# Per-engine pass counters at the 16-query unit of the prompt attention loop

A Trainium2 kernel in raw Bass, reviewed for correctness before it was run.

## The reference

~~~python
import math, functools
import jax, jax.numpy as jnp
from jax import lax
import numpy as np
D_MODEL = 1024
BATCH = 1
SEQ = 1024
DEPTH = 1
DEC_BATCH = 8
DEC_SEQ = 1
PAST_LEN = 2048
PAGE_SIZE = 128
HEAD_DIM = 64
N_HEADS = D_MODEL // HEAD_DIM
N_KV_HEADS = 4
GROUP = N_HEADS // N_KV_HEADS
D_ATTN = N_HEADS * HEAD_DIM
D_KV = N_KV_HEADS * HEAD_DIM
D_RNN = D_MODEL
RNN_BLOCKS = 16
RNN_BLOCK = D_RNN // RNN_BLOCKS
RNN_CONV = 4
RG_C = 8.0
D_FF = ((8 * D_MODEL // 3 + 127) // 128) * 128
FFN_CONV = 3
META_TOKENS = 16
BLOCK = 128
EPS = 1e-6
SB_SCALE = 1.0 / math.sqrt(HEAD_DIM)
SB_BIAS_INIT = -8.0
D_IN = D_ATTN + 2 * D_KV + 2 * D_RNN + 2 * D_MODEL
SPLITS = (D_ATTN, D_ATTN + D_KV, D_ATTN + 2 * D_KV, D_ATTN + 2 * D_KV + D_RNN,
          D_ATTN + 2 * D_KV + 2 * D_RNN)
kernel_name = 'hybrid_stickbreak_rglru_convffn_step'
def rms_norm(x, g):
    xf = x.astype(jnp.float32)
    y = xf * lax.rsqrt(jnp.mean(xf * xf, axis=-1, keepdims=True) + EPS)
    return (y * g.astype(jnp.float32)).astype(x.dtype)
def causal_dwconv(u, buf, w, b):
    t = u.shape[1]
    ucat = jnp.concatenate([buf.astype(u.dtype), u], axis=1)
    out = b + sum(ucat[:, j:j + t] * w[j] for j in range(w.shape[0]))
    return out, ucat[:, t:]
def stick_breaking_weights(z, mask):
    log_keep = jnp.where(mask, jax.nn.log_sigmoid(-z), 0.0)
    later = jnp.concatenate([log_keep[..., 1:], jnp.zeros_like(log_keep[..., :1])], axis=-1)
    tail = lax.cumsum(later, axis=z.ndim - 1, reverse=True)
    return jnp.where(mask, jnp.exp(jax.nn.log_sigmoid(z) + tail), 0.0)
def attend_prompt(q, k, v, bias):
    b, t = q.shape[:2]
    pad = (-META_TOKENS) % BLOCK
    qp = jnp.pad(q, ((0, 0), (pad, 0), (0, 0), (0, 0), (0, 0)))
    kp = jnp.pad(k, ((0, 0), (pad, 0), (0, 0), (0, 0))).astype(jnp.float32)
    vp = jnp.pad(v, ((0, 0), (pad, 0), (0, 0), (0, 0))).astype(jnp.float32)
    tp = t + pad
    k_pos = jnp.arange(tp)
    k_valid = k_pos >= pad
    bias_f = bias.astype(jnp.float32)[None, :, :, None, None]
    def one_block(start):
        qb = lax.dynamic_slice_in_dim(qp, start, BLOCK, axis=1).astype(jnp.float32)
        q_pos = start + jnp.arange(BLOCK)
        mask = (k_pos[None, :] < q_pos[:, None]) & k_valid[None, :]
        z = jnp.einsum('bqhgd,bshd->bhgqs', qb, kp) * SB_SCALE + bias_f
        w = stick_breaking_weights(z, mask)
        return jnp.einsum('bhgqs,bshd->bqhgd', w, vp)
    out = lax.map(one_block, jnp.arange(tp // BLOCK) * BLOCK)
    out = jnp.moveaxis(out, 0, 1).reshape(b, tp, D_ATTN)
    return out[:, pad:].astype(q.dtype)
def attend_sample(q, k, v, bias, past_k, past_v):
    b, s = q.shape[:2]
    p = past_k.shape[1]
    qf = q.astype(jnp.float32) * SB_SCALE
    z = jnp.concatenate([
        jnp.einsum('bqhgd,bshd->bhgqs', qf, past_k.astype(jnp.float32)),
        jnp.einsum('bqhgd,bshd->bhgqs', qf, k.astype(jnp.float32))], axis=-1)
    z = z + bias.astype(jnp.float32)[None, :, :, None, None]
    q_pos = p + jnp.arange(s)
    k_pos = jnp.arange(p + s)
    mask = k_pos[None, :] < q_pos[:, None]
    w = stick_breaking_weights(z, mask)
    out = (jnp.einsum('bhgqs,bshd->bqhgd', w[..., :p], past_v.astype(jnp.float32))
           + jnp.einsum('bhgqs,bshd->bqhgd', w[..., p:], v.astype(jnp.float32)))
    return out.reshape(b, s, D_ATTN).astype(q.dtype)
def rg_lru(xc, h0, w_rgate, b_rgate, w_igate, b_igate, lam):
    b, t, _ = xc.shape
    xb = xc.reshape(b, t, RNN_BLOCKS, RNN_BLOCK)
    r = jax.nn.sigmoid(jnp.einsum('btnc,ncd->btnd', xb, w_rgate).reshape(b, t, D_RNN) + b_rgate).astype(jnp.float32)
    i = jax.nn.sigmoid(jnp.einsum('btnc,ncd->btnd', xb, w_igate).reshape(b, t, D_RNN) + b_igate).astype(jnp.float32)
    log_a = -RG_C * r * jax.nn.softplus(-lam.astype(jnp.float32))
    a = jnp.exp(log_a)
    u = jnp.sqrt(-jnp.expm1(2.0 * log_a)) * i * xc.astype(jnp.float32)
    def combine(lhs, rhs):
        al, bl = lhs
        ar, br = rhs
        return al * ar, ar * bl + br
    a_cum, b_cum = lax.associative_scan(combine, (a, u), axis=1)
    h = a_cum * h0.astype(jnp.float32)[:, None] + b_cum
    return h.astype(xc.dtype), h[:, -1].astype(xc.dtype)
def hybrid_layer(x, attend, rnn_h0, rnn_buf, ffn_buf, lw):
    (g_mix, w_in, sb_bias, w_rnn_conv, b_rnn_conv, w_rgate, b_rgate, w_igate, b_igate,
     rglru_lambda, w_out, g_ffn, w_up, w_ffn_conv, b_ffn_conv, w_down) = lw
    b, t, _ = x.shape
    n = rms_norm(x, g_mix)
    q, k, v, xr, gr, gates = jnp.split(n @ w_in, SPLITS, axis=-1)
    q = q.reshape(b, t, N_KV_HEADS, GROUP, HEAD_DIM)
    k = k.reshape(b, t, N_KV_HEADS, HEAD_DIM)
    v = v.reshape(b, t, N_KV_HEADS, HEAD_DIM)
    attn = attend(q, k, v, sb_bias.reshape(N_KV_HEADS, GROUP))
    xc, rnn_buf_new = causal_dwconv(xr, rnn_buf, w_rnn_conv, b_rnn_conv)
    hseq, h_last = rg_lru(xc, rnn_h0, w_rgate, b_rgate, w_igate, b_igate, rglru_lambda)
    rnn = hseq * jax.nn.gelu(gr)
    gate_a, gate_b = jnp.split(jax.nn.sigmoid(gates), 2, axis=-1)
    x = x + (gate_a * attn + gate_b * rnn) @ w_out
    up, ffn_buf_new = causal_dwconv(rms_norm(x, g_ffn) @ w_up, ffn_buf, w_ffn_conv, b_ffn_conv)
    ua, ub = jnp.split(up, 2, axis=-1)
    x = x + (jax.nn.gelu(ua) * ub) @ w_down
    return x, k, v, h_last, rnn_buf_new, ffn_buf_new
def setup_inputs(seed: int = 0) -> dict:
    key = jax.random.key(seed)
    ks = jax.random.split(key, 28)
    def nrm(k, shape, scale):
        return jax.random.normal(k, shape, jnp.float32) * scale
    n_pages = PAST_LEN // PAGE_SIZE
    n_phys = (DEC_BATCH * n_pages * 5) // 4
    page_table = jax.random.permutation(ks[4], n_phys)[:DEC_BATCH * n_pages].reshape(DEC_BATCH, n_pages).astype(jnp.int32)
    u = jax.random.uniform(ks[17], (DEPTH, D_RNN), jnp.float32, minval=0.9, maxval=0.999)
    a_base = u ** (1.0 / RG_C)
    lam = jnp.log(a_base) - jnp.log1p(-a_base)
    return {
        'x_prompt': nrm(ks[0], (BATCH, SEQ, D_MODEL), 1.0),
        'x_sample': nrm(ks[1], (DEC_BATCH, DEC_SEQ, D_MODEL), 1.0),
        'cache_k': nrm(ks[2], (DEPTH, n_phys, PAGE_SIZE, N_KV_HEADS, HEAD_DIM), 1.0),
        'cache_v': nrm(ks[3], (DEPTH, n_phys, PAGE_SIZE, N_KV_HEADS, HEAD_DIM), 1.0),
        'page_table': page_table,
        'state_rnn_h': nrm(ks[5], (DEPTH, DEC_BATCH, D_RNN), 0.5),
        'state_rnn_conv': nrm(ks[6], (DEPTH, DEC_BATCH, RNN_CONV - 1, D_RNN), 1.0),
        'state_ffn_conv': nrm(ks[7], (DEPTH, DEC_BATCH, FFN_CONV - 1, 2 * D_FF), 1.0),
        'meta_tokens': nrm(ks[8], (META_TOKENS, D_MODEL), 1.0),
        'g_mix': 1.0 + nrm(ks[9], (DEPTH, D_MODEL), 0.02),
        'w_in': nrm(ks[10], (DEPTH, D_MODEL, D_IN), D_MODEL ** -0.5),
        'sb_bias': SB_BIAS_INIT + nrm(ks[25], (DEPTH, N_HEADS), 0.1),
        'w_rnn_conv': nrm(ks[11], (DEPTH, RNN_CONV, D_RNN), RNN_CONV ** -0.5),
        'b_rnn_conv': nrm(ks[12], (DEPTH, D_RNN), 0.01),
        'w_rgate': nrm(ks[13], (DEPTH, RNN_BLOCKS, RNN_BLOCK, RNN_BLOCK), RNN_BLOCK ** -0.5),
        'b_rgate': nrm(ks[14], (DEPTH, D_RNN), 0.01),
        'w_igate': nrm(ks[15], (DEPTH, RNN_BLOCKS, RNN_BLOCK, RNN_BLOCK), RNN_BLOCK ** -0.5),
        'b_igate': nrm(ks[16], (DEPTH, D_RNN), 0.01),
        'rglru_lambda': lam,
        'w_out': nrm(ks[18], (DEPTH, D_MODEL, D_MODEL), D_MODEL ** -0.5),
        'g_ffn': 1.0 + nrm(ks[19], (DEPTH, D_MODEL), 0.02),
        'w_up': nrm(ks[20], (DEPTH, D_MODEL, 2 * D_FF), D_MODEL ** -0.5),
        'w_ffn_conv': nrm(ks[21], (DEPTH, FFN_CONV, 2 * D_FF), FFN_CONV ** -0.5),
        'b_ffn_conv': nrm(ks[22], (DEPTH, 2 * D_FF), 0.01),
        'w_down': nrm(ks[23], (DEPTH, D_FF, D_MODEL), D_FF ** -0.5),
        'g_final': 1.0 + nrm(ks[24], (D_MODEL,), 0.02),
    }
def reference(x_prompt, x_sample, cache_k, cache_v, page_table, state_rnn_h, state_rnn_conv,
              state_ffn_conv, meta_tokens, g_mix, w_in, sb_bias, w_rnn_conv, b_rnn_conv, w_rgate,
              b_rgate, w_igate, b_igate, rglru_lambda, w_out, g_ffn, w_up, w_ffn_conv, b_ffn_conv,
              w_down, g_final):
    dt = x_prompt.dtype
    b = x_prompt.shape[0]
    db = x_sample.shape[0]
    per_layer = (g_mix, w_in, sb_bias, w_rnn_conv, b_rnn_conv, w_rgate, b_rgate, w_igate, b_igate,
                 rglru_lambda, w_out, g_ffn, w_up, w_ffn_conv, b_ffn_conv, w_down)
    xp = jnp.concatenate([jnp.broadcast_to(meta_tokens[None].astype(dt), (b, META_TOKENS, D_MODEL)), x_prompt], axis=1)
    pk, pv, ph, prc, pfc = [], [], [], [], []
    for layer in range(DEPTH):
        lw = tuple(p[layer] for p in per_layer)
        xp, k, v, h, rb, fb = hybrid_layer(
            xp, attend_prompt, jnp.zeros((b, D_RNN), dt),
            jnp.zeros((b, RNN_CONV - 1, D_RNN), dt), jnp.zeros((b, FFN_CONV - 1, 2 * D_FF), dt), lw)
        pk.append(k); pv.append(v); ph.append(h); prc.append(rb); pfc.append(fb)
    y_prompt = rms_norm(xp, g_final)[:, META_TOKENS:]
    xs = x_sample
    sk, sv, sh, src, sfc = [], [], [], [], []
    for layer in range(DEPTH):
        lw = tuple(p[layer] for p in per_layer)
        past_k = cache_k[layer][page_table].reshape(db, -1, N_KV_HEADS, HEAD_DIM)
        past_v = cache_v[layer][page_table].reshape(db, -1, N_KV_HEADS, HEAD_DIM)
        attend = functools.partial(attend_sample, past_k=past_k, past_v=past_v)
        xs, k, v, h, rb, fb = hybrid_layer(
            xs, attend, state_rnn_h[layer], state_rnn_conv[layer], state_ffn_conv[layer], lw)
        sk.append(k); sv.append(v); sh.append(h); src.append(rb); sfc.append(fb)
    y_sample = rms_norm(xs, g_final)
    return (y_prompt, y_sample,
            jnp.stack(pk), jnp.stack(pv), jnp.stack(ph), jnp.stack(prc), jnp.stack(pfc),
            jnp.stack(sk), jnp.stack(sv), jnp.stack(sh), jnp.stack(src), jnp.stack(sfc))
_drawn_inputs = setup_inputs
def setup_inputs(seed=0):
    import zlib
    import numpy as np
    out = dict(_drawn_inputs(seed))
    spreads = {}
    factors = {'cache_k': 4.882,
     'cache_v': 4.01,
     'g_mix': 2.782,
     'sb_bias': 8.0,
     'b_rgate': 26.51,
     'b_igate': 22.631,
     'g_ffn': 2.855,
     'b_ffn_conv': 7.45,
     'g_final': 8.003}
    for name, (base, spread) in spreads.items():
        noise = np.random.default_rng([zlib.crc32(name.encode()), seed]).standard_normal(out[name].shape)
        drawn = base * np.exp(spread * noise) if base else spread * noise
        out[name] = __import__('jax').numpy.asarray(drawn.astype(out[name].dtype))
    for name, factor in factors.items():
        out[name] = (out[name] * factor).astype(out[name].dtype)
    return out
~~~

## The kernel before

This version passed the check below.

Parts that the change does not touch are left out, as marked.

~~~python
import concourse.bass as bass
from concourse import mybir
from contextlib import ExitStack
F32, F32R, BF16, I32 = mybir.dt.float32, mybir.dt.float32r, mybir.dt.bfloat16, mybir.dt.int32
ALU, ACT = mybir.AluOpType, mybir.ActivationFunctionType
P = 128
D = 1024
KT = D // P
SEQ, META, DEC = 1024, 16, 8
HD, HEADS, KVH = 64, 16, 4
PROMPT = META + SEQ
FIRST = DEC
LAST = DEC + PROMPT
COLS = 1050
CHUNKS = 3
CW = COLS // CHUNKS
TILES = 9
HEAD_ROWS = DEC + META
K_COL, V_COL, XR_COL, GR_COL, GA_COL, GB_COL = 1024, 1280, 1536, 2560, 3584, 4608
DFF = 2816
FT = DFF // P
EPS = 1e-6
PAGES, PAGE, N_PHYS = 16, 128, 160
R_CONVSTATE, R_H0, R_CONVW, R_CONVB, R_BR, R_BI, R_LAM, R_GMIX, R_GFFN, N_ROWS = 0, 24, 32, 36, 37, 38, 39, 40, 41, 42
F_STATE, F_W, F_B, F_ROWS = 0, 16, 19, 20
# ... lines 26 to 51 left out
def phase_qkv(nc, g, sem):
    ctx = ExitStack()
    with ctx:
        sb = lambda name, shape, dt=F32: ctx.enter_context(nc.sbuf_tensor(name, shape, dt))
        pb = lambda name, shape: ctx.enter_context(nc.psum_tensor(name, shape, F32))
# ... lines 57 to 106 left out
        with nc.Block() as block:
            @block.sync
            def _(sp):
                def load_w(slot, index, col):
                    sp.wait_ge(w_lo_ready, index)
                    sp.dma_start(w_raw[:, slot, :, :], w_view[:, :, bass.ds(col, P)]).then_inc(w_in[slot], 16)
                sp.sem_inc(q_stored[0], 32)
                sp.sem_inc(q_stored[1], 32)
                for r, n, src in ((R_CONVSTATE, 24, g.state_rnn_conv.rearrange("o s j d -> (o s j) d")),
                                  (R_H0, 8, g.state_rnn_h[0]), (R_CONVW, 4, g.w_rnn_conv[0]),
# ... lines 117 to 172 left out
            def _(pool):
                pool.sem_inc(w_lo_ready, 2)
                pool.memset(g.ident[:, :], 0.0).then_inc(consts, 1)
                pool.memset(g.tri[:, :], 1.0).then_inc(consts, 1)
# ... lines 177 to 196 left out
            def _(act):
                own = Chain(act, act_step)
                act.sem_inc(proj_out, 2)
                def square(t):
                    _, nr = token_tile(t)
# ... lines 202 to 306 left out
            def _(pe):
                pe.sem_inc(proj_done, 6)
                pe.wait_ge(consts, 3)
                pe.wait_ge(rows_in, 16 * 9)
# ... lines 311 to 345 left out
BLOCK_ORDER = (8, 0, 7, 1, 6, 2, 5, 3, 4)
UNITS = tuple((a, b) for a in range(2) for b in BLOCK_ORDER)
SLOTS = len(UNITS)
Z_AT = (0, 1040, 1056, 0, 144, 928, 1200, 0, 400, 928, 0, 16, 928, 1072, 0, 272, 1040, 1440)
Z_RING = 1968
Z_BANK_AT = {0: 1040, 1: 1024, 2: 1024, 3: 1024}
LAG = 2
SUMS_RING = 2096
# ... lines 354 to 359 left out
GROUPS_TO = [0]
for _, _b in UNITS:
    GROUPS_TO.append(GROUPS_TO[-1] + len(key_groups(_b)))
GROUPS = GROUPS_TO[-1]
CHUNK_ORDER = [(w, c) for w in ("xr", "ga", "gr") for c in range(CHUNKS)] + \
    [("rg", 0), ("gb", 0), ("ig", 0), ("rg", 1), ("gb", 1), ("ig", 1), ("rg", 2), ("gb", 2), ("ig", 2)]
STEPS_EARLY = (8, 8, 6, 6, 6, 6, 6, 6, 6, 6, 4, 4)
PLACES = []
# ... lines 368 to 390 left out
def phase_mix(nc, g, sem):
    ctx = ExitStack()
    with ctx:
        sb = lambda name, shape, dt=F32: ctx.enter_context(nc.sbuf_tensor(name, shape, dt))
        pb = lambda name, shape: ctx.enter_context(nc.psum_tensor(name, shape, F32))
# ... lines 396 to 402 left out
        sums = sb("b_sums", [P, SUMS_RING])
        never = sb("b_never", [P, P], BF16)
        ident_b = sb("b_ident_b", [P, P], BF16)
        w_t = sb("b_w_t", [P, 2, 4, P])
        xr = sb("b_xr", [P, COLS])
        xc = sb("b_xc", [P, COLS])
        gr = sb("b_gr", [P, COLS])
        gb = sb("b_gb", [P, COLS])
        rg = sb("b_rg", [P, COLS])
        ig = sb("b_ig", [P, COLS])
        gate_w = sb("b_gate_w", [P, 2, P])
        pc = sb("b_pc", [P, N_ROWS])
        rc = sb("b_rc", [P, 4])
        page = sb("b_page", [P, 2, 2, KVH * HD])
        k_t = sb("b_k_t", [P, 4, P])
        zd = sb("b_zd", [P, HEADS, PAGES])
        softd = sb("b_softd", [P, HEADS, PAGES])
        posd = sb("b_posd", [P, HEADS, PAGES])
        spd = sb("b_spd", [P, HEADS, PAGES + 1])
        laterd = sb("b_laterd", [P, HEADS, PAGES + 1])
        vacc = sb("b_vacc", [P, 2, 8])
        p_proj = pb("b_p_proj", [P, 2, 512])
        p_z = pb("b_p_z", [P, 3 * 512])
        p_wt = pb("b_p_wt", [P, 4, P])
        p_av = pb("b_p_av", [P, 512])
        p_kt = pb("b_p_kt", [P, 512])
        p_zd = p_av[:, 256:512].rearrange("p (h n) -> p h n", n=PAGES)
        p_td = p_kt[:, 0:256].rearrange("p (h n) -> p h n", n=PAGES)
        p_vd = p_kt[:, 0:16].rearrange("p (a h) -> p a h", a=2)
        w_in = [sem(f"b_w_in{s}") for s in range(2)]
        q_arr = [sem(f"b_q_arr{s}") for s in range(2)]
        k_arr, v_arr, gw_arr = sem("b_k_arr"), sem("b_v_arr"), sem("b_gw_arr")
        page_arr = [sem(f"b_page_arr{s}") for s in range(2)]
        page_used = sem("b_page_used")
        inits = sem("b_inits")
        w_hi_ready = sem("b_w_hi_ready")
        w_lo_ready = sem("b_w_lo_ready")
        proj_done = sem("b_proj_done")
        proj_out = sem("b_proj_out")
        qk_done = sem("b_qk_done")
        z_copied = sem("b_z_copied")
        pos_done = sem("b_pos_done")
        soft_done = sem("b_soft_done")
        summed = sem("b_summed")
        arg_ready = sem("b_arg_ready")
        w_ready = sem("b_w_ready")
        wt_turned = sem("b_wt_turned")
        wt_out = sem("b_wt_out")
        av_group = sem("b_av_group")
        av_out = sem("b_av_out")
        kt_out = sem("b_kt_out")
        zd_done = sem("b_zd_done")
        zd_read = sem("b_zd_read")
        posd_done = sem("b_posd_done")
        softd_done = sem("b_softd_done")
        laterd_done = sem("b_laterd_done")
        td_done = sem("b_td_done")
        argd_ready = sem("b_argd_ready")
        wd_ready = sem("b_wd_ready")
        vd_added = sem("b_vd_added")
        att_out = sem("b_att_out")
        xc_ready = sem("b_xc_ready")
        tail_done = sem("b_tail_done")
        tail_act = sem("b_tail_act")
        act_step = sem("b_act_step")
        dve_step = sem("b_dve_step")
        gated = sem("b_gated")
        root_used = sem("b_root_used")
        masks = sem("b_masks")
        passed = sem("b_passed")
        w_view = g.w_in.rearrange("o (k p) c -> p (o k) c", p=P)
        T_GR, T_GA, T_GB, T_R, T_I, T_Y, T_SQRT, T_LN, T_A, T_RS, TAIL = range(11)
        with nc.Block() as block:
            @block.sync
            def _(sp):
                def load_w(slot, index, col):
                    sp.wait_ge(w_lo_ready, index)
                    sp.dma_start(w_raw[:, slot, :, :], w_view[:, :, bass.ds(col, P)]).then_inc(w_in[slot], 16)
                def load_pages(i, j):
                    cache = g.cache_k if j < 8 else g.cache_v
                    numbers = [sp.value_load(g.table[0:1, bass.ds(i * PAGES + (2 * (j % 8) + n), 1)],
                                             min_val=0, max_val=N_PHYS - 1) for n in range(2)]
                    sp.wait_ge(page_used, nth(i, 16, j))
                    for n in range(2):
                        src = cache[0].rearrange("n t h d -> n t (h d)")[bass.ds(numbers[n], 1), :, :]
                        sp.dma_start(page[:, j % 2, n, :], src.rearrange("a t c -> (a t) c"))\
                          .then_inc(page_arr[j % 2], 16)
                def load_q(i, a):
                    sp.wait_ge(qk_done, nth(i, SLOTS, 9 * a + 8))
                    sp.dma_start(q_in[:, a, :], g.q_scr[bass.ds(i * 2 + a, 1), :, :]
                                 .rearrange("a p c -> p (a c)")).then_inc(q_arr[a], 16)
                load_w(0, 1, XR_COL)
                sp.wait_ge(inits, 7)
                with sp.Fori(0, KT, 1) as i:
                    group = i // 2
                    load_q(i, 0)
                    load_pages(i, 0)
                    load_q(i, 1)
                    sp.dma_start(k_in[0:HD, :], g.k_scr[bass.ds(group, 1), :, :]
                                 .rearrange("a p c -> p (a c)")).then_inc(k_arr, 16)
                    load_w(1, nth(i, 4, 1), i * P + GA_COL)
                    sp.wait_ge(av_group, nth(i, GROUPS, GROUPS - 1))
                    sp.dma_start(v_in[0:META, 0, :], g.v_scr[0:META, bass.ds(group * HD, HD)]).then_inc(v_arr, 16)
                    sp.dma_start(v_in[:, 1:TILES, :], g.v_scr[META:PROMPT, bass.ds(group * HD, HD)]
                                 .rearrange("(t p) d -> p t d", p=P)).then_inc(v_arr, 16)
                    load_pages(i, 1)
                    sp.wait_ge(proj_done, nth(i, SLOTS, SLOTS - 1))
                    for n, w in ((0, g.w_rgate), (1, g.w_igate)):
                        for h in range(2):
                            sp.dma_start(gate_w[HD * h:HD * (h + 1), n, HD * h:HD * (h + 1)],
                                         w[0, bass.ds(i * 2 + h, 1), :, :].rearrange("a p c -> p (a c)"))\
                              .then_inc(gw_arr, 16)
                    load_w(0, nth(i, 4, 2), i * P + GR_COL)
                    for j in range(2, 16):
                        load_pages(i, j)
                        if j == 2:
                            load_w(1, nth(i, 4, 3), i * P + GB_COL)
                        if j == 6:
                            load_w(0, nth(i, 4, 4), i * P + (XR_COL + P))
            @block.gpsimd
            def _(pool):
                pool.sem_inc(w_lo_ready, 2)
                for n, (part, value) in enumerate(((z[:, 0:P], 0.0), (gate_w[:, :, :], 0.0), (k_in[HD:HD + 1, :], 1.0),
                                                   (xc[:, LAST:COLS], 0.0), (zd[:, :, :], 0.0),
                                                   (spd[:, :, PAGES:PAGES + 1], 0.0))):
                    if n:
                        pool.wait_ge(inits, n)
                    pool.memset(part, value).then_inc(inits, 1)
                pool.affine_select(out=z[:, 0:P], in_=z[:, 0:P], compare_op=ALU.is_gt, fill=-1e30, base=0,
                                   pattern=[[-1, P]], channel_multiplier=1).then_inc(inits, 1)
                def low_part(slot, index):
                    pool.wait_ge(w_hi_ready, index)
                    pool.tensor_tensor(w_lo[:, slot, :, :], w_raw[:, slot, :, :],
                                       w_hi[:, slot, :, :].bitcast(F32), ALU.subtract).then_inc(w_lo_ready, 1)
                low_part(0, 1)
                with pool.Fori(0, KT, 1) as i:
                    for t in range(4):
                        low_part((t + 1) % 2, nth(i, 4, t + 1))
            @block.scalar
            def _(act):
                own = Chain(act, act_step)
                act.sem_inc(proj_out, 2)
                def high_part(slot, chunks, turns):
                    act.wait_ge(w_in[slot], turns)
# ... lines 547 to 586 left out
                            zs, so = z[0:nq, Z_AT[s]:Z_AT[s] + nk], sums[0:nq, soft_at(s):soft_at(s) + nk]
                            act.wait_ge(z_copied, nth(i, SLOTS, s, 2))
                            act.wait_ge(summed, nth(i, SLOTS, s))
                            own.step(act.activation(so, zs, ACT.Abs))
                            own.step(act.activation(so, so, ACT.Exp, scale=-1.0))
                            act.activation(so, so, ACT.Ln, bias=1.0).then_inc(soft_done, 1)
                        if 1 <= s <= SLOTS:
                            a, b, q0, nq, nk = unit(s - 1)
                            zs = z[0:nq, Z_AT[s - 1]:Z_AT[s - 1] + nk]
                            act.wait_ge(arg_ready, nth(i, SLOTS, s - 1, 1))
                            act.activation(zs, zs, ACT.Exp).then_inc(w_ready, 1)
                        if s == SLOTS + 1:
                            gates(i)
                        for n in chunks_of(s):
                            what, c = CHUNK_ORDER[n]
                            cols = slice(CW * c, CW * (c + 1))
                            if what == "ga":
                                out = g.mix[:, bass.ds(i + 1, 1), cols].rearrange("p a c -> p (a c)")
                            else:
                                out = {"xr": xr, "gr": gr, "gb": gb, "rg": rg, "ig": ig}[what][:, cols]
                            if n == 0 and not first:
                                act.wait_ge(root_used, nth(i, 1, 0) - 1)
                            if n == 6 and not first:
                                act.wait_ge(tail_done, nth(i, 1, 0) - 1)
                            act.wait_ge(proj_done, nth(i, SLOTS, n, SLOTS))
                            act.activation(out, p_proj[:, n % 2, 0:CW], ACT.Copy).then_inc(proj_out, 1)
                        if not first:
                            late_tail(i - 1, s)
                        if s == 8:
                            act.wait_ge(zd_read, nth(i, 1, 0))
                            own.step(act.activation(softd[:, :, :], zd[:, :, :], ACT.Abs))
                            own.step(act.activation(softd[:, :, :], softd[:, :, :], ACT.Exp, scale=-1.0))
                            act.activation(softd[:, :, :], softd[:, :, :], ACT.Ln, bias=1.0).then_inc(softd_done, 1)
                        if s == 11:
                            act.wait_ge(argd_ready, nth(i, 1, 0))
                            act.activation(zd[:, :, :], zd[:, :, :], ACT.Exp).then_inc(wd_ready, 1)
                    assert own.n == 2 * SLOTS + 2
                    tail(i)
                slots(0, True)
                with act.Fori(1, KT, 1) as i:
                    slots(i, False)
                for s in range(2):
                    late_tail(KT - 1, s)
            @block.vector
            def _(dve):
                own = Chain(dve, dve_step)
                for s, n in ((z_copied, 2), (summed, 2), (arg_ready, 1), (wt_out, 1), (av_out, 1),
                             (vd_added, 1)):
                    dve.sem_inc(s, n)
                dve.wait_ge(inits, 7)
                dve.wait_ge(masks, 2)
                def turn_out(i, s, n):
                    a, b, q0, nq, nk = unit(s)
                    q = GROUPS_TO[s] + n
                    blocks = key_groups(b)[n]
                    full = [m for m, _, size in blocks if size == P]
                    dve.wait_ge(wt_turned, nth(i, GROUPS, q, GROUPS))
                    dve.wait_ge(av_group, nth(i, GROUPS, q - 2, GROUPS))
                    if full and len(blocks) > len(full):
                        dve.tensor_copy(w_t[:, q % 2, 0:len(full), 0:nq], p_wt[:, 0:len(full), 0:nq])
                    if len(blocks) > len(full):
                        r = len(full)
                        dve.tensor_copy(w_t[0:META, q % 2, r, 0:nq], p_wt[0:META, r, 0:nq]).then_inc(wt_out, 1)
                    else:
                        dve.tensor_copy(w_t[:, q % 2, 0:len(full), 0:nq], p_wt[:, 0:len(full), 0:nq])\
                           .then_inc(wt_out, 1)
                def values_out(i, s):
                    a, b, q0, nq, nk = unit(s)
                    dve.wait_ge(av_group, nth(i, GROUPS, GROUPS_TO[s + 1] - 1, GROUPS))
                    rows = slice(HD * a, HD * (a + 1))
                    dve.tensor_copy(g.mix[rows, bass.ds(i, 1), FIRST + q0:FIRST + q0 + nq]
                                    .rearrange("p a c -> p (a c)"),
                                    p_av[rows, P * (s % 2):P * (s % 2) + nq]).then_inc(av_out, 1)
                def conv(i, s):
                    cw = lambda j: pc[:, R_CONVW + j:R_CONVW + j + 1]
                    cb = pc[:, R_CONVB:R_CONVB + 1]
                    if s == 4:
                        own.mark(dve.tensor_copy(pc[:, :], g.par[:, bass.ds(i, 1), :].rearrange("p a r -> p (a r)")))
                        own.mark(dve.tensor_copy(rc[:, :], g.rates[:, :, bass.ds(i, 1)].rearrange("p r a -> p (r a)")))
                        dve.wait_ge(proj_out, nth(i, SLOTS, 2, 2))
                        own.mark(dve.tensor_copy(g.x_out[:, bass.ds(i, 1), 0:DEC].rearrange("p a c -> p (a c)"),
                                                 xr[:, 0:DEC]))
                        own.step(dve.tensor_copy(g.x_out[:, bass.ds(i, 1), DEC:DEC + 3].rearrange("p a c -> p (a c)"),
                                                 xr[:, LAST - 3:LAST]))
                        own.step(dve.tensor_scalar(xc[:, 0:DEC], xr[:, 0:DEC], cw(3), cb, ALU.mult, ALU.add))
                        for j in range(3):
                            own.step(dve.scalar_tensor_tensor(xc[:, 0:DEC], pc[:, R_CONVSTATE + j:R_CONVSTATE + 24:3],
                                                              cw(j), xc[:, 0:DEC], ALU.mult, ALU.add))
                    if s == 5:
                        own.step(dve.memset(xr[:, FIRST - 3:FIRST], 0.0))
                        own.step(dve.tensor_scalar(xc[:, FIRST:LAST], xr[:, FIRST:LAST], cw(3), cb,
                                                   ALU.mult, ALU.add))
                    if s in (7, 8, 10):
                        j = {7: 2, 8: 1, 10: 0}[s]
                        ins = dve.scalar_tensor_tensor(xc[:, FIRST:LAST], xr[:, FIRST - 3 + j:LAST - 3 + j], cw(j),
                                                       xc[:, FIRST:LAST], ALU.mult, ALU.add)
                        if j:
                            own.step(ins)
                        else:
                            ins.then_inc(xc_ready, 1)
                CONV_STEPS = 8 + 2 + 2
                def decode(i, s):
                    if s < 8:
                        dve.wait_ge(page_used, nth(i, 16, s, 2))
                        if s:
                            dve.wait_ge(zd_done, nth(i, 8, s - 1))
                        dve.tensor_copy(k_t[:, :, :].rearrange("p a c -> p (a c)"), p_kt[:, :]).then_inc(kt_out, 1)
                    if s == 8:
                        dve.wait_ge(zd_done, nth(i, 8, 7))
                        dve.tensor_tensor(zd[:, :, :], p_zd,
                                          g.bias_all[:, :].unsqueeze(2).to_broadcast([P, HEADS, PAGES]),
                                          ALU.add).then_inc(zd_read, 1)
                        dve.wait_ge(zd_read, nth(i, 1, 0))
                        dve.tensor_scalar(posd[:, :, :], zd[:, :, :], 0.0, None, ALU.max).then_inc(posd_done, 1)
                        dve.wait_ge(posd_done, nth(i, 2, 0))
                    if s == 9:
                        dve.wait_ge(softd_done, nth(i, 1, 0))
                        dve.tensor_tensor(spd[:, :, 0:PAGES], softd[:, :, :], posd[:, :, :],
                                          ALU.add).then_inc(posd_done, 1)
                        dve.wait_ge(posd_done, nth(i, 2, 1))
                        flat = lambda x: x[:, :, :].rearrange("p h n -> p (h n)")
                        n = HEADS * (PAGES + 1)
                        dve.tensor_tensor_scan(flat(laterd)[:, 0:n - 1][:, ::-1],
                                               flat(g.page_mask)[:, 0:n - 1][:, ::-1],
                                               flat(spd)[:, 1:n][:, ::-1], 0.0,
                                               ALU.mult, ALU.add).then_inc(laterd_done, 1)
                    if s == 10:
                        dve.wait_ge(td_done, nth(i, 1, 0))
                        dve.tensor_tensor(zd[:, :, :], zd[:, :, :], p_td, ALU.subtract).then_inc(argd_ready, 1)
                    if s >= 12:
                        dve.wait_ge(page_used, nth(i, 16, s - 4, 2))
                        if s == 12:
                            dve.tensor_copy(vacc[:, :, :], p_vd).then_inc(vd_added, 1)
                        else:
                            dve.tensor_tensor(vacc[:, :, :], vacc[:, :, :], p_vd, ALU.add).then_inc(vd_added, 1)
                        dve.wait_ge(vd_added, nth(i, 8, s - 12, 1))
                def decode_values_out(i):
                    for pair in range(2):
                        for half in range(2):
# ... lines 726 to 768 left out
                TAIL_STEPS, LATE_STEPS = 0, 11
# ... lines 770 to 792 left out
                            pos = sums[0:nq, pos_at(u):pos_at(u) + nk]
                            dve.wait_ge(z_copied, nth(i, SLOTS, u, 2))
                            dve.wait_ge(arg_ready, nth(i, SLOTS, u))
                            dve.tensor_scalar(pos, zs, 0.0, None, ALU.max).then_inc(pos_done, 1)
                            dve.wait_ge(pos_done, nth(i, SLOTS, u))
                            dve.wait_ge(soft_done, nth(i, SLOTS, u))
                            dve.tensor_tensor_scan(pos[:, ::-1], so[:, ::-1], pos[:, ::-1], 0.0, ALU.add, ALU.add)\
                               .then_inc(summed, 1)
                        if groups > 1:
                            turn_out(i, v, 1)
                        if 1 <= s <= SLOTS:
                            dve.wait_ge(summed, nth(i, SLOTS, u, 2))
                            dve.tensor_tensor(zs, zs, pos, ALU.subtract).then_inc(arg_ready, 1)
                        if groups > 2:
                            turn_out(i, v, 2)
                        if groups:
                            values_out(i, v)
                        decode(i, s)
                        if not first:
                            late_tail(i - 1, s)
                        conv(i, s)
                    tail(i)
                    assert own.n == CONV_STEPS + TAIL_STEPS + (0 if first else LATE_STEPS), own.n
                    decode_values_out(i)
                slots(0, True)
                with dve.Fori(1, KT, 1) as i:
                    slots(i, False)
                own.turn(KT * (CONV_STEPS + TAIL_STEPS + LATE_STEPS) - LATE_STEPS, 0, 0)
                for s in (0, 1, 3, 4, 5):
                    late_tail(KT - 1, s)
                dve.wait_ge(tail_done, KT)
                own.step(dve.tensor_tensor(g.gate_dec[:, :, :], g.gate_dec[:, :, :], g.att_dec[:, :, :],
                                           ALU.mult))
                own.step(dve.tensor_tensor(g.mix[:, 0:KT, 0:DEC], g.mix[:, 0:KT, 0:DEC], g.gate_dec[:, :, :],
                                           ALU.add))
            @block.tensor
            def _(pe):
                for s, n in ((proj_done, SLOTS), (qk_done, SLOTS), (wt_turned, GROUPS), (av_group, GROUPS),
                             (page_used, 2)):
                    pe.sem_inc(s, n)
                pe.wait_ge(masks, 2)
                def scores(i, s):
                    a, b, q0, nq, nk = unit(s)
                    zp = Z_BANK_AT.get(b, 0)
                    if s == 0:
                        pe.wait_ge(k_arr, 16 * nth(i, 1, 0))
                    if s % 9 == 0:
                        pe.wait_ge(q_arr[a], 16 * nth(i, 1, 0))
                    alone = s == 0 or score_banks(s) & score_banks(s - 1)
                    pe.wait_ge(z_copied, nth(i, SLOTS, s + 1 if alone else s))
                    diagonal = zp + nk - nq
                    c = zp
                    while c < zp + nk:
                        e = min(zp + nk, (c // 512 + 1) * 512)
                        m = max(c, diagonal)
                        last = pe.matmul(p_z[0:nq, c:e], q_in[:, a, q0:q0 + nq], k_in[:, c - zp:e - zp],
                                         start=True, stop=m >= e)
                        if m < e:
                            last = pe.matmul(p_z[0:nq, m:e], ident_b[0:nq, 0:nq],
                                             never[0:nq, m - diagonal:e - diagonal], start=False, stop=True)
                        c = e
                    last.then_inc(qk_done, 1)
                def turn(i, s, n):
                    a, b, q0, nq, nk = unit(s)
                    q = GROUPS_TO[s] + n
                    if n == 0:
                        pe.wait_ge(w_ready, nth(i, SLOTS, s))
                    pe.wait_ge(wt_out, nth(i, GROUPS, q))
                    if b == 0:
                        pe.sem_inc(passed, 1)
                    for r, (m, k0, size) in enumerate(key_groups(b)[n]):
                        last = pe.transpose(p_wt[0:size, r, 0:nq], z[0:nq, Z_AT[s] + k0:Z_AT[s] + k0 + size],
                                            g.ident[0:nq, 0:nq])
                    last.then_inc(wt_turned, 1)
                def values(i, s, n):
                    a, b, q0, nq, nk = unit(s)
                    q = GROUPS_TO[s] + n
                    groups = key_groups(b)
                    if s == 0 and n == 0:
                        pe.wait_ge(v_arr, 32 * nth(i, 1, 0))
                    if n == 0:
                        pe.wait_ge(av_out, nth(i, SLOTS, s))
                    if n == 0 and s == 9 - LAG:
                        pe.wait_ge(zd_read, nth(i, 1, 0))
                    pe.wait_ge(wt_out, nth(i, GROUPS, q, 1))
                    for r, (m, k0, size) in enumerate(groups[n]):
                        last = pe.matmul(p_av[HD * a:HD * (a + 1), P * (s % 2):P * (s % 2) + nq],
                                         v_in[0:size, m, :], w_t[0:size, q % 2, r, 0:nq],
                                         start=(n == 0 and r == 0), stop=(m == 0))
                    last.then_inc(av_group, 1)
                def decode(i, s):
                    if 1 <= s <= 8:
                        j = s - 1
                        pe.wait_ge(kt_out, nth(i, 8, j))
                        if s > LAG:
                            pe.wait_ge(av_out, nth(i, SLOTS, s - LAG))
                        for n in range(2):
                            for pair in range(2):
                                last = pe.matmul(p_zd[:, 8 * pair:8 * (pair + 1), 2 * j + n], k_t[:, 2 * n + pair, :],
                                                 g.q_block[:, pair, bass.ds(i, 1), :].rearrange("p a h -> p (a h)"),
                                                 start=True, stop=True)
                        last.then_inc(zd_done, 1)
                    if s < 8:
                        pe.wait_ge(page_arr[s % 2], 32 * nth(i, 8, s // 2))
                        if s == 0:
                            pe.wait_ge(vd_added, nth(i, 8, -1, 1))
                        for n in range(2):
                            for pair in range(2):
                                r = 2 * n + pair
                                last = pe.transpose(p_kt[:, P * r:P * (r + 1)],
                                                    page[:, s % 2, n, P * pair:P * (pair + 1)], g.ident[:, :])
                        last.then_inc(page_used, 1)
                    if s == 10:
                        pe.wait_ge(laterd_done, nth(i, 1, 0))
                        pe.matmul(p_td, g.tri[:, :], spd[:, :, 0:PAGES], start=True, stop=False)
                        pe.matmul(p_td, g.ones[:, :], laterd[:, :, 0:PAGES], start=False, stop=True)\
                          .then_inc(td_done, 1)
                    if s >= 12:
                        j = s - 12
                        if j == 0:
                            pe.wait_ge(wd_ready, nth(i, 1, 0))
                        else:
                            pe.wait_ge(vd_added, nth(i, 8, j - 1, 1))
                        pe.wait_ge(page_arr[j % 2], 32 * nth(i, 8, 4 + j // 2))
                        for pair in range(2):
                            for n in range(2):
                                last = pe.matmul(p_vd[:, pair, :], page[:, j % 2, n, P * pair:P * (pair + 1)],
                                                 zd[:, 8 * pair:8 * (pair + 1), 2 * j + n], start=(n == 0),
                                                 stop=(n == 1))
                        last.then_inc(page_used, 1)
                def project_piece(i, n, k0, k1):
                    what, c = CHUNK_ORDER[n]
                    if k0 == 0:
                        pe.wait_ge(proj_out, nth(i, SLOTS, n))
                    if what in ("rg", "ig"):
                        if n == 9:
                            pe.wait_ge(xc_ready, nth(i, 1, 0))
                            pe.wait_ge(gw_arr, 64 * nth(i, 1, 0))
                        last = pe.matmul(p_proj[:, n % 2, 0:CW], gate_w[:, 0 if what == "rg" else 1, :],
# ... lines 932 to 959 left out
def phase_out(nc, g, sem):
    ctx = ExitStack()
    with ctx:
        sb = lambda name, shape, dt=F32: ctx.enter_context(nc.sbuf_tensor(name, shape, dt))
        pb = lambda name, shape: ctx.enter_context(nc.psum_tensor(name, shape, F32))
# ... lines 965 to 1094 left out
FPAIR = 2
TURNS = FT // FPAIR
UPC = 2 * FPAIR * CHUNKS
DOWNC = KT * CHUNKS
def phase_ffn(nc, g, sem):
    ctx = ExitStack()
    with ctx:
        sb = lambda name, shape, dt=F32: ctx.enter_context(nc.sbuf_tensor(name, shape, dt))
        pb = lambda name, shape: ctx.enter_context(nc.psum_tensor(name, shape, F32))
# ... lines 1104 to 1139 left out
        with nc.Block() as block:
# ... lines 1141 to 1168 left out
            def _(pool):
                pool.sem_inc(lo_ready, 2)
                pool.memset(y[:, 0:KT, :], 0.0).then_inc(inits, 1)
                def low_up(slot, index, raw):
# ... lines 1173 to 1190 left out
            def _(act):
                act.sem_inc(up_out, 2)
                def high_up(slot, chunks, raw, turns):
                    act.wait_ge(w_arr[raw], turns)
# ... lines 1195 to 1249 left out
            def _(dve):
                own = Chain(dve, dve_step)
                for s, n in ((conv_done, 2), (down_out, 4), (prod_done, 2)):
                    dve.sem_inc(s, n)
                CONV = 7
                def conv(i, u):
# ... lines 1256 to 1317 left out
            def _(pe):
                for s, n in ((up_done, 6), (down_done, DOWNC)):
                    pe.sem_inc(s, n)
                pe.wait_ge(par_arr, 16 * 18)
                for half in range(2):
# ... lines 1323 to 1354 left out
def phase_last(nc, g, sem):
    ctx = ExitStack()
    with ctx:
        sb = lambda name, shape, dt=F32: ctx.enter_context(nc.sbuf_tensor(name, shape, dt))
        pb = lambda name, shape: ctx.enter_context(nc.psum_tensor(name, shape, F32))
# ... lines 1360 to 1471 left out
def hybrid_step(nc, a, o):
    ctx = ExitStack()
    with ctx:
        sb = lambda name, shape, dt=F32: ctx.enter_context(nc.sbuf_tensor(name, shape, dt))
        sem = lambda name: ctx.enter_context(nc.semaphore(name))
# ... lines 1477 to 1494 left out
        g.q_scr = nc.dram_tensor("q_scr", (HEADS, HD + 1, PROMPT), F32).ap()
        g.k_scr = nc.dram_tensor("k_scr", (KVH, HD, PROMPT), F32).ap()
        g.x1_scr = nc.dram_tensor("x1_scr", (HEAD_ROWS + SEQ, D), F32).ap()
        g.v_scr = nc.dram_tensor("v_scr", (PROMPT, KVH * HD), F32).ap()
# ... lines 1499 to 1504 left out
_INS = ['x_prompt', 'x_sample', 'cache_k', 'cache_v', 'page_table', 'state_rnn_h', 'state_rnn_conv',
# ... lines 1506 to 1508 left out
_OUTS = [('y_prompt', (1, SEQ, D)), ('y_sample', (DEC, 1, D)),
# ... lines 1510 to 1514 left out
def kernel(**inputs):
# ... lines 1516 to 1520 left out
    for name in _INS:
        x = np.ascontiguousarray(inputs[name])
        arrays[f"in_{name}"] = x
        ins[name] = nc.dram_tensor(f"in_{name}", x.shape, mybir.dt.from_np(x.dtype), kind="ExternalInput").ap()
    for name, shape in _OUTS:
        outs[name] = nc.dram_tensor(f"out_{name}", shape, F32, kind="ExternalOutput").ap()
# ... lines 1527 to 1530 left out
~~~

## The change

The mixing phase counts how often the tensor engine reaches the short attention unit, the block with `b == 0`. The change turns that one counter into two. The tensor engine keeps `passed[0]`, raised before the unit's transposes. The vector engine gets `passed[1]`, raised in `values_out` once the unit's value products are known to be finished. Each engine then has a counter of its own, and the data path stays as it was.

~~~diff
--- before.py
+++ after.py
@@ -468,9 +468,9 @@
         dve_step = sem("b_dve_step")
         gated = sem("b_gated")
         root_used = sem("b_root_used")
         masks = sem("b_masks")
-        passed = sem("b_passed")
+        passed = [sem(f"b_passed{s}") for s in range(2)]
         w_view = g.w_in.rearrange("o (k p) c -> p (o k) c", p=P)
         T_GR, T_GA, T_GB, T_R, T_I, T_Y, T_SQRT, T_LN, T_A, T_RS, TAIL = range(11)
         with nc.Block() as block:
             @block.sync
@@ -652,8 +652,10 @@
                            .then_inc(wt_out, 1)
                 def values_out(i, s):
                     a, b, q0, nq, nk = unit(s)
                     dve.wait_ge(av_group, nth(i, GROUPS, GROUPS_TO[s + 1] - 1, GROUPS))
+                    if b == 0:
+                        dve.sem_inc(passed[1], 1)
                     rows = slice(HD * a, HD * (a + 1))
                     dve.tensor_copy(g.mix[rows, bass.ds(i, 1), FIRST + q0:FIRST + q0 + nq]
                                     .rearrange("p a c -> p (a c)"),
                                     p_av[rows, P * (s % 2):P * (s % 2) + nq]).then_inc(av_out, 1)
@@ -858,9 +860,9 @@
                     if n == 0:
                         pe.wait_ge(w_ready, nth(i, SLOTS, s))
                     pe.wait_ge(wt_out, nth(i, GROUPS, q))
                     if b == 0:
-                        pe.sem_inc(passed, 1)
+                        pe.sem_inc(passed[0], 1)
                     for r, (m, k0, size) in enumerate(key_groups(b)[n]):
                         last = pe.transpose(p_wt[0:size, r, 0:nq], z[0:nq, Z_AT[s] + k0:Z_AT[s] + k0 + size],
                                             g.ident[0:nq, 0:nq])
                     last.then_inc(wt_turned, 1)
~~~

## The check

The check is the build for the chip, then a run in the instruction-level simulator with its race detector on. The run must end, and the outputs must be finite and agree with the reference within bounds. The ways it can end:

A. it passes
B. a data race: two accesses to the same memory (SBUF, PSUM or DRAM) that nothing orders, a PSUM bank conflict among them
C. a semaphore race: a wait that different increments can meet, or an increment or clear that is not ordered with a wait and can change what the wait sees
D. deadlock or hang: instructions wait on each other for ever, whether the build finds the cycle, the simulator stops, or the run times out
E. NaN or inf turns up in an output or on the way
F. wrong values: finite, but they differ from the reference by more than the check allows
G. a read of memory that was never written or still holds another tile's data, or an access out of bounds
H. the build refuses the kernel: no space, an operand or instruction that the hardware rules do not allow, or a check of the builder such as low-precision accumulation
I. the chip stops the program with an error

## The review, before the run

**What changes in the instruction streams.** The tensor engine issues the same increment at the same place, on a semaphore with a new name. The vector engine gains one `dve.sem_inc(passed[1], 1)`. It sits between `dve.wait_ge(av_group, ...)` and the copy from `p_av` to `g.mix`. No operand, shape, dtype or address changes.

**Does the copy still wait for the matmuls?** Yes. The wait precedes the increment and the increment precedes the `tensor_copy`, all in the vector engine's one in-order stream. If the builder attaches a wait to the next instruction, the increment carries it and still holds back the copy behind it. The tensor engine's version already has this shape: two waits, `pe.sem_inc(passed, 1)`, then the transpose. That form passed.

**Is the PSUM slot freed too early?** No. The half of `p_av` at `P * (s % 2)` is released by `.then_inc(av_out, 1)`, which remains on the `tensor_copy`. The tensor engine's `pe.wait_ge(av_out, nth(i, SLOTS, s))` therefore still follows completion of the read. The new increment comes from the sequencer and would not be a completion signal, as the Trainium skill's PSUM page explains for a trailing nop. It would be unsafe as a release, but no shown line waits on it.

**Counts.** `BLOCK_ORDER` contains 0 once and `UNITS` repeats it for two heads, so `b == 0` at slots 1 and 10. `values_out` runs once per unit, so `passed[1]` gains 2 per trip and 16 over eight trips. `passed[0]` also gains 2 per trip if the 16-key block forms a single key group, as its size suggests. No wait compares either value. Counts on `av_group`, `av_out`, `wt_out`, `wt_turned` and `w_ready` are untouched.

**Semaphore race.** `passed[0]` is raised only by the tensor engine and `passed[1]` only by the vector engine. With no waiter, no wait can be met by the wrong increment. The semaphore contexts belong to `hybrid_step`, so their exit comes after every phase. The old `passed` lived under the same rule.

**Deadlock.** An increment blocks nothing. The new instruction adds no wait, so no cycle can arise from it.

**Build-time Python.** `b` comes from `unit(s)` and is a plain integer, so the `if` is resolved while building. This covers the unrolled `slots(0, True)` and the `Fori` body alike. `sem_inc` inside a loop already works on the tensor engine, and `dve.sem_inc` is already used before the loop. The names `b_passed0` and `b_passed1` do not collide. The `own.n` assertions count only `Chain` steps, and the increment is not one.

**Semaphore budget.** This phase grows from 46 to 47 semaphores. `sem` enters them all in the outer context, so five phases hold theirs together. The Trainium skill's overview gives 256 per core. That leaves 209, before any reserved ones, for the other four phases, so one more is unlikely to overflow.

**Vector engine chaining.** The copy reads PSUM and writes SBUF, and no earlier same-engine result depended on the missing gap. A sequencer instruction in between leaves the data path as before.

**Uninitialised reads and numerics.** Nothing new is read, and no arithmetic changes.

**Least trust.** The elided lines of `phase_mix` deserve it. `passed` is now a list, so a leftover `wait_ge(passed, ...)` there would break the build. In the shown code the only use is in `turn`, and it was updated to `passed[0]`. A counter with no consumer also fits the earlier passing version. The remaining doubt is the semaphore total of the unseen phases.

Chances: A 92%, B 1.5%, C 1.5%, D 1.5%, E 0.3%, F 0.7%, G 0.3%, H 2%, I 0.2%.

Forecast: A

## The result

The version passed the check.

## An earlier try

An earlier version of this change failed with a data race:

~~~text
RaceCondition: Single-core race (core 0)
READ(b_xr) without proper synchronization with prior op WRITE(b_xr) which is DVE instruction #134, but this READ is only synchronized with DVE instructions through #128.
Prior Instruction I-2449 : DVE Memset wait:S[b_proj_out]>=5 out=[dt.float32@b_xr_set+5:[[1050, 128], [1, 3]]] mode=Const constant=0  update:S[b_dve_step]++1
Current Instruction I-2450 : DVE TensorCopy out=[dt.float32@x_out_set:[[88, 128], [1, 8]]] in=[dt.float32@b_xr_set:[[1050, 128], [1, 8]]]  update:S[b_dve_step]++1
~~~

From that version to this one:

~~~diff
--- before.py
+++ after.py
@@ -463,19 +463,19 @@
         att_out = sem("b_att_out")
         xc_ready = sem("b_xc_ready")
         tail_done = sem("b_tail_done")
         tail_act = sem("b_tail_act")
         act_step = sem("b_act_step")
         dve_step = sem("b_dve_step")
         gated = sem("b_gated")
         root_used = sem("b_root_used")
         masks = sem("b_masks")
-        passed = sem("b_passed")
+        passed = [sem(f"b_passed{s}") for s in range(2)]
         w_view = g.w_in.rearrange("o (k p) c -> p (o k) c", p=P)
         T_GR, T_GA, T_GB, T_R, T_I, T_Y, T_SQRT, T_LN, T_A, T_RS, TAIL = range(11)
         with nc.Block() as block:
             @block.sync
             def _(sp):
                 def load_w(slot, index, col):
                     sp.wait_ge(w_lo_ready, index)
                     sp.dma_start(w_raw[:, slot, :, :], w_view[:, :, bass.ds(col, P)]).then_inc(w_in[slot], 16)
                 def load_pages(i, j):
@@ -647,39 +647,41 @@
                     if len(blocks) > len(full):
                         r = len(full)
                         dve.tensor_copy(w_t[0:META, q % 2, r, 0:nq], p_wt[0:META, r, 0:nq]).then_inc(wt_out, 1)
                     else:
                         dve.tensor_copy(w_t[:, q % 2, 0:len(full), 0:nq], p_wt[:, 0:len(full), 0:nq])\
                            .then_inc(wt_out, 1)
                 def values_out(i, s):
                     a, b, q0, nq, nk = unit(s)
                     dve.wait_ge(av_group, nth(i, GROUPS, GROUPS_TO[s + 1] - 1, GROUPS))
+                    if b == 0:
+                        dve.sem_inc(passed[1], 1)
                     rows = slice(HD * a, HD * (a + 1))
                     dve.tensor_copy(g.mix[rows, bass.ds(i, 1), FIRST + q0:FIRST + q0 + nq]
                                     .rearrange("p a c -> p (a c)"),
                                     p_av[rows, P * (s % 2):P * (s % 2) + nq]).then_inc(av_out, 1)
                 def conv(i, s):
                     cw = lambda j: pc[:, R_CONVW + j:R_CONVW + j + 1]
                     cb = pc[:, R_CONVB:R_CONVB + 1]
                     if s == 4:
                         own.mark(dve.tensor_copy(pc[:, :], g.par[:, bass.ds(i, 1), :].rearrange("p a r -> p (a r)")))
                         own.mark(dve.tensor_copy(rc[:, :], g.rates[:, :, bass.ds(i, 1)].rearrange("p r a -> p (r a)")))
                         dve.wait_ge(proj_out, nth(i, SLOTS, 2, 2))
-                        own.mark(dve.memset(xr[:, FIRST - 3:FIRST], 0.0))
                         own.mark(dve.tensor_copy(g.x_out[:, bass.ds(i, 1), 0:DEC].rearrange("p a c -> p (a c)"),
                                                  xr[:, 0:DEC]))
                         own.step(dve.tensor_copy(g.x_out[:, bass.ds(i, 1), DEC:DEC + 3].rearrange("p a c -> p (a c)"),
                                                  xr[:, LAST - 3:LAST]))
                         own.step(dve.tensor_scalar(xc[:, 0:DEC], xr[:, 0:DEC], cw(3), cb, ALU.mult, ALU.add))
                         for j in range(3):
                             own.step(dve.scalar_tensor_tensor(xc[:, 0:DEC], pc[:, R_CONVSTATE + j:R_CONVSTATE + 24:3],
                                                               cw(j), xc[:, 0:DEC], ALU.mult, ALU.add))
                     if s == 5:
+                        own.step(dve.memset(xr[:, FIRST - 3:FIRST], 0.0))
                         own.step(dve.tensor_scalar(xc[:, FIRST:LAST], xr[:, FIRST:LAST], cw(3), cb,
                                                    ALU.mult, ALU.add))
                     if s in (7, 8, 10):
                         j = {7: 2, 8: 1, 10: 0}[s]
                         ins = dve.scalar_tensor_tensor(xc[:, FIRST:LAST], xr[:, FIRST - 3 + j:LAST - 3 + j], cw(j),
                                                        xc[:, FIRST:LAST], ALU.mult, ALU.add)
                         if j:
                             own.step(ins)
                         else:
@@ -853,19 +855,19 @@
                         c = e
                     last.then_inc(qk_done, 1)
                 def turn(i, s, n):
                     a, b, q0, nq, nk = unit(s)
                     q = GROUPS_TO[s] + n
                     if n == 0:
                         pe.wait_ge(w_ready, nth(i, SLOTS, s))
                     pe.wait_ge(wt_out, nth(i, GROUPS, q))
                     if b == 0:
-                        pe.sem_inc(passed, 1)
+                        pe.sem_inc(passed[0], 1)
                     for r, (m, k0, size) in enumerate(key_groups(b)[n]):
                         last = pe.transpose(p_wt[0:size, r, 0:nq], z[0:nq, Z_AT[s] + k0:Z_AT[s] + k0 + size],
                                             g.ident[0:nq, 0:nq])
                     last.then_inc(wt_turned, 1)
                 def values(i, s, n):
                     a, b, q0, nq, nk = unit(s)
                     q = GROUPS_TO[s] + n
                     groups = key_groups(b)
                     if s == 0 and n == 0:
~~~

## Which parts matter

Each of these was run through the same check:

- the change without its part at lines 656 to 656 (from `rows = slice(HD * a, HD * (a + 1))`) of the kernel before: passed the check

## Why

**The new vector increment.** `dve.sem_inc(passed[1], 1)` stands after the `av_group` wait and before the copy out of `p_av`. The copy is behind the same wait as before, because the vector engine takes one in-order stream. No shown line waits on either entry of `passed`, so no wait can be met early and no cycle can pass through it.

The run with that part left out also passed, as did the kernel before. The increment is therefore neither needed for the check nor harmful in the simulator.

**The bank that `values_out` reads.** `p_av` is `[P, 512]` in F32, one whole bank, so the two 128-column ranges that the units use share it, with `p_zd` in columns 256 to 511. Its release is `.then_inc(av_out, 1)`, still on the `tensor_copy`.

The tool message prints `S[b_proj_out]>=5` for `nth(i, SLOTS, 2, 2)`. That fits `nth` giving index plus one plus base on the first trip. `av_out` starts at 1 through the loop over `dve.sem_inc(s, n)`. On that reading, `pe.wait_ge(av_out, nth(i, SLOTS, s))` asks for s + 1 on the first trip, which is the preset plus the copies of units 0 to s − 1. The tensor engine thus starts the value products of unit s only after the copy of unit s − 1 has completed.

A likely slip would be to hand this release to the new `sem_inc` instead of the copy. The release would then no longer be a completion signal for the copy's read of the bank (not run).

**The renamed tensor increment.** `pe.sem_inc(passed[0], 1)` stands where `passed` stood, between the `wt_out` wait and the transposes. Leaving `passed` bare there would give a list to `sem_inc`, and the build would stop in Python (not run).

**The clearing of `xr`.** The earlier try failed here. Apart from the counters, its only difference is the place and form of one memset. The kernel before also has a single `passed`, has the memset at `s == 5`, and passed. The memset decides, and the counters had no part in the cure.

In the earlier try `own.mark(dve.memset(xr[:, FIRST - 3:FIRST], 0.0))` came directly before the copy of `xr[:, 0:DEC]`. `FIRST` and `DEC` are 8, so the memset writes columns 5 to 7 and the copy reads 0 to 7. The printed copy carries an update of `b_dve_step` but no wait, and the tool says it was "only synchronized with DVE instructions through #128". Program order on one engine did not count as ordering.

A wait alone would not have saved that version. Columns 5 to 7 hold three of the eight sample tokens, and they would have been zero before `x_out` and `xc[:, 0:DEC]` were formed (not run).

Here the memset comes at `s == 5` under `own.step`, after both copies and after the chain of steps on `xc[:, 0:DEC]`. The operations at 7, 8 and 10 that need the zeros come later still. The body of `Chain` is left out; that `step` waits and `mark` does not is inferred from the tool message and the passing runs.

The assertion on `own.n` would not have caught the slip. The earlier arrangement has nine entries at 4 and one at 5, this one eight and two, and two more follow at 7 and 8, so the sum is 12 either way.

**Not settled.** The runs do not show what the counters are for. The semaphore total over all phases is not printed either; it was evidently within the limit.

## On a chip

No run on a chip is shown, so a pass leaves open how the extra sequencer instruction behaves there. The Trainium skill's PSUM page says an increment on a sequencer-only instruction can fire before earlier engine work has finished. That is harmless here because no shown line waits on `passed`.

## The review in hindsight

The forecast was right. The deciding step was the search for consumers: "It would be unsafe as a release, but no shown line waits on it." Together with the check that `.then_inc(av_out, 1)` stays on the `tensor_copy`, this closes both the race and the deadlock. The run without the vector increment agrees that it carries no load.

One flaw is real but small. The review speaks of "the PSUM slot" and a half of `p_av` being released, and gives no count. `p_av` is one bank, so freeing halves separately would not be enough against a bank conflict. The preset of 1 on `av_out` and the wait for s + 1 show that unit s waits for the copy of unit s − 1, whichever of the two column ranges they use; the decode products in `p_zd`, in the same bank, rest on waits of their own.

The memset of `xr`, where the earlier try failed, was untouched by this change, and the review did not discuss it.

## What to carry to other kernels

When a bare semaphore increment is added, look for every wait on that semaphore and confirm that the real release is still attached to the instruction that does the work. When a clear is placed beside reads of the same buffer, write out the column ranges and check both an explicit wait between the two and which must come first. The race detector here did not accept program order on the vector engine as ordering. A step count that stays the same after lines move proves nothing about order.
